# A change to a kernel

A Trainium2 kernel in Tile. Each change is traced through the code before it is run; then its result is given, and at the end why.

## The inputs

From the reference program:

~~~python
D_MODEL = 1024
BATCH = 1
SEQ = 512
DEPTH = 2
MIX_WIDTH = D_MODEL
SGU_CHUNK = 128
SGU_WIDTH = MIX_WIDTH // 2
SGU_GROUPS = 4
SGU_GROUP_DIM = SGU_WIDTH // SGU_GROUPS
ATT_WIDTH = MIX_WIDTH - SGU_WIDTH
ATT_HEAD_DIM = 64
ATT_HEADS = ATT_WIDTH // ATT_HEAD_DIM
IDX_HEADS = 4
IDX_HEAD_DIM = 64
TOPK_MAX = 256
ROPE_THETA = 500000.0
ROPE_FRACTION = 4
D_FF = 2816
Q_BLOCK = 128
RMS_EPS = 1e-6
N_MOD = 9
OFF_SGU_U = 0
OFF_SGU_V = OFF_SGU_U + SGU_WIDTH
OFF_Q = OFF_SGU_V + SGU_WIDTH
OFF_K = OFF_Q + ATT_WIDTH
OFF_V = OFF_K + ATT_WIDTH
OFF_IQ = OFF_V + ATT_WIDTH
OFF_IK = OFF_IQ + IDX_HEADS * IDX_HEAD_DIM
OFF_IW = OFF_IK + IDX_HEAD_DIM
PROJ_WIDTH = OFF_IW + IDX_HEADS
DEPTH_2 = 1
MEM_LEN = 256
HEAD_DIM = 64
LRU_WIDTH = D_MODEL // 2
LRU_BLOCKS = 8
LRU_BLOCK_W = LRU_WIDTH // LRU_BLOCKS
CONV_W = 4
LRU_C = 8.0
MOBA_HEADS = 4
MOBA_WIDTH = MOBA_HEADS * HEAD_DIM
MOBA_BLOCK = 256
MOBA_TOPK = 3
Q_CHUNK = 128
MEM_HEADS = 4
MEM_WIDTH = MEM_HEADS * HEAD_DIM
def setup_inputs(seed=0):
    out = dict(first_inputs(seed))
    for name, value in second_inputs(seed + 1).items():
        if name != "x":
            out[name + "_2"] = value
    return out
def setup_inputs(seed=0):
    import zlib
    import numpy as np
    out = dict(_drawn_inputs(seed))
    spreads = {}
    factors = {'ada_b': 2.798,
     'norm_ffn1': 8.0,
     'norm_mix': 5.538,
     'sgu_b': 8.0,
     'norm_ffn2': 8.0,
     'ffn1_norm_2': 6.474,
     'mix_norm_2': 4.797,
     'mem_norm_2': 8.0,
     'lru_conv_b_2': 10.167,
     'lru_a_b_2': 64.0,
     'lru_x_b_2': 45.988,
     'moba_q_norm_2': 27.766,
     'moba_k_norm_2': 24.904,
     'mem_q_norm_2': 8.0,
     'mem_k_norm_2': 8.0,
     'ffn2_norm_2': 21.596}
    for name, (base, spread) in spreads.items():
        noise = np.random.default_rng([zlib.crc32(name.encode()), seed]).standard_normal(out[name].shape)
        drawn = base * np.exp(spread * noise) if base else spread * noise
        out[name] = __import__('jax').numpy.asarray(drawn.astype(out[name].dtype))
    for name, factor in factors.items():
        out[name] = (out[name] * factor).astype(out[name].dtype)
    return out
~~~

## The kernel

This version passes the check below.

~~~python
from contextlib import ExitStack
import numpy as np
import concourse.bass as bass
import concourse.tile as tile
from concourse import mybir
from concourse._compat import with_exitstack
F32 = mybir.dt.float32
F32R = mybir.dt.float32r
I32 = mybir.dt.int32
AF = mybir.ActivationFunctionType
ALU = mybir.AluOpType
AX = mybir.AxisListType
L = 2
D = 1024
KD = D // 128
S = 512
NTB = S // 128
FF = 2816
KF = FF // 128
KH = KF // 2
HALF = S // 2
EPS = 1e-6
NEG = -3.0e38
GONE = -3.4e38
MAGIC = 12582912.0
PC = {}
_off = 0
for _n, _w in (
    ("ada_b", L * 72), ("norm_ffn1", L * 8), ("norm_mix", L * 8), ("norm_ffn2", L * 8),
    ("final_norm", 8), ("ffn1_norm_2", 8), ("mix_norm_2", 8), ("mem_norm_2", 8), ("ffn2_norm_2", 8),
    ("conv_w", 16), ("conv_b", 4), ("a_b", 4), ("x_b", 4), ("lam", 4),
    ("qn", 1), ("kn", 1), ("mqn", 1), ("mkn", 1), ("c", 8),
):
    PC[_n] = _off
    _off += _w
NPC = _off
CC = {}
_off = 0
for _n, _w in (("ident", 128), ("ones", 1), ("head", 2), ("invf", 1), ("sign", 1), ("halfpi", 1), ("zero", 1)):
    CC[_n] = _off
    _off += _w
NCC = _off
UNITS = ("iq", "k0", "k1", "q0", "q1", "v0", "v1", "va0", "va1", "u0", "u1")
UNITS2 = ("x0", "x1", "mk", "mq", "mv", "cq", "g0", "g1")
@with_exitstack
def body(ctx, tc, x_d, pos_d, pc_d, cst_d, cb_d, al_d, ada_d, f_in_d, f_out_d, iki_d, mix_d, sguw_d,
         sgub_d, mo_d, gate_d, mem_d, memw_d, mix2_d, out_d):
    nc = tc.nc
    PE, ACT, V, GP, SP = nc.tensor, nc.scalar, nc.vector, nc.gpsimd, nc.sync
    const = ctx.enter_context(tc.tile_pool(name="const", bufs=1))
    up = ctx.enter_context(tc.tile_pool(name="u", bufs=56))
    wp = ctx.enter_context(tc.tile_pool(name="w", bufs=2))
    sp = ctx.enter_context(tc.tile_pool(name="s", bufs=8))
    pp = ctx.enter_context(tc.tile_pool(name="ps", bufs=4, space=bass.MemoryType.PSUM))
    def U(dt=F32):
        return up.tile([128, 512], dt, tag="u", name="u")
    def PS():
        return pp.tile([128, 512], F32, tag="ps", name="ps")
    def PA():
        return pp.tile([128, 512], F32, tag="pa", name="pa")
    def pull(g, us):
        while us > 0:
            c = next(g, None)
            if c is None:
                return False
            us -= c
        return True
    def drain(g):
        pull(g, 1.0e9)
    def SM(n, tag="sm", bufs=4):
        return sp.tile([128, 16], F32, tag=tag, name="sm", bufs=bufs)[:, :n]
    def f(ap):
        return ap.bitcast(F32)
    cst = const.tile([128, NCC], F32, name="cst")
    pc = const.tile([128, NPC], F32, name="pc")
    ACT.dma_start(cst, cst_d)
    ACT.dma_start(pc, pc_d)
    def cc(name, w=1):
        return cst[:, CC[name]:CC[name] + w]
    def col(name, j=0, w=1):
        return pc[:, PC[name] + j:PC[name] + j + w]
    ident = cc("ident", 128)
    ones = cc("ones")
    xt = [up.tile([128, 512], F32, tag="u", name=f"x{k}") for k in range(KD)]
    for k in range(KD):
        SP.dma_start(xt[k], x_d[k])
    bg = []
    steps = []
    def run_bg(n):
        for _ in range(n):
            if bg:
                bg.pop(0)()
    half_done = []
    def run_step():
        if half_done:
            half_done.pop()()
        if steps:
            p = steps.pop(0)
            fn = ada_piece(*p) if isinstance(p, tuple) else p()
            if fn is not None:
                half_done.append(fn)
    last_load = [None]
    def load(src, dt=F32):
        t = U(dt)
        with tc.issue_after(last_load[0]):
            SP.dma_start(t, src)
        return t
    def wload(src, n, tag="", cap=2048):
        raw = wp.tile([128, 2048], F32, tag="raw", name="raw", bufs=3)
        last_load[0] = SP.dma_start(raw[:, :n], src).ins
        hi = wp.tile([128, cap], F32R, tag="hi" + tag, name="hi", bufs=2)
        ACT.copy(hi[:, :n], raw[:, :n])
        lo = wp.tile([128, cap], F32R, tag="lo" + tag, name="lo", bufs=2)
        V.tensor_tensor(lo[:, :n], raw[:, :n], f(hi[:, :n]), op=ALU.subtract)
        return hi[:, :n], lo[:, :n]
    def mm3(out, w, x, start, stop):
        PE.matmul(out, w[0], x[0], start=start, stop=False)
        PE.matmul(out, w[0], x[1], start=False, stop=False)
        PE.matmul(out, w[1], x[0], start=False, stop=stop)
    def split(src):
        hi = U(F32R)
        ACT.copy(hi, src)
        lo = U(F32R)
        V.tensor_tensor(lo, src, f(hi), op=ALU.subtract)
        return hi, lo
    def rsqrt(v, n, tag="nw"):
        y = SM(n, tag + "y")
        t = SM(n, tag + "t")
        a = SM(n, tag + "a")
        V.tensor_scalar(y.bitcast(I32), v.bitcast(I32), -0.5, 1597463007.0, op0=ALU.mult, op1=ALU.add)
        V.tensor_scalar(a, v, -0.5, None, op0=ALU.mult)
        cols = [slice(j, j + 1) for j in range(n)] if n <= 4 else [slice(0, n)]
        for _ in range(3):
            for j in cols:
                if n <= 4:
                    V.scalar_tensor_tensor(t[:, j], y[:, j], y[:, j], a[:, j], op0=ALU.mult, op1=ALU.mult)
                else:
                    V.tensor_tensor(t, y, y, op=ALU.mult)
                    V.tensor_tensor(t, t, a, op=ALU.mult)
            for j in cols:
                V.scalar_tensor_tensor(y[:, j], t[:, j], 1.5, y[:, j], op0=ALU.add, op1=ALU.mult)
        return y
    def bcast(out, c, n=128):
        PE.matmul(out, c.to_broadcast([128, n]), ident, start=True, stop=True)
    mods = {}
    cact = const.tile([128, 8], F32, name="cact")
    ACT.activation(cact, col("c", 0, 8), AF.Silu)
    def ada_piece(l, i):
        if i == 0:
            mods[l] = const.tile([128, 72], F32, name=f"mod{l}")
        first = l == 0 and i < 8
        if first:
            parts = [U() for _ in range(4)]
            for j in range(4):
                SP.dma_start(parts[j], ada_d[l, i, :, j * 512:(j + 1) * 512])
            ws = [parts[k // 2][:, (k % 2) * 256:(k % 2 + 1) * 256] for k in range(KD)]
        else:
            raw = wp.tile([128, 2048], F32, tag="raw", name="raw", bufs=3)
            SP.dma_start(raw, ada_d[l, i])
            ws = [raw[:, k * 256:(k + 1) * 256] for k in range(KD)]
        direct = 3 if first else 0
        acc = sp.tile([128, 256], F32, tag="acc", name="acc", bufs=2)
        for k in range(KD - direct):
            if k == 0:
                V.tensor_scalar(acc, ws[k], cact[:, 0:1], None, op0=ALU.mult)
            else:
                V.scalar_tensor_tensor(acc, ws[k], cact[:, k:k + 1], acc, op0=ALU.mult, op1=ALU.add)
        def columns():
            p = PA()
            for j in range(2):
                js = slice(j * 128, (j + 1) * 128)
                for k in range(KD - direct, KD):
                    PE.matmul(p[:, j:j + 1], ws[k][:, js], cact[:, k:k + 1], start=(k == KD - direct), stop=False)
                PE.matmul(p[:, j:j + 1], acc[:, js], ones, start=(direct == 0), stop=True)
            m = mods[l]
            if i < 8:
                dst = m[:, 0:16].rearrange("p (a b) -> p a b", a=2)[:, :, i]
                b = col("ada_b", l * 72, 16).rearrange("p (a b) -> p a b", a=2)[:, :, i]
            else:
                c0 = 16 + (i - 8) * 2
                dst = m[:, c0:c0 + 2]
                b = col("ada_b", l * 72 + c0, 2)
            V.tensor_tensor(dst, p[:, 0:2], b, op=ALU.add)
        return columns
    def comp(l, c):
        return mods[l][:, c * 8:(c + 1) * 8]
    h = [None] * KD
    class Norm:
        def __init__(self, gain, shift=None, gain2=None, xo=False):
            self.gain, self.shift, self.gain2 = gain, shift, gain2
            self.ss = U()
            self.ss2 = U() if gain2 is not None else None
            self.seen = set()
        def add(self, k, sl):
            first = sl.start not in self.seen
            self.seen.update(range(sl.start, sl.stop, HALF))
            for ss, g in ((self.ss, None), (self.ss2, self.gain2)):
                if ss is None:
                    continue
                kw = {} if g is None else {"scale": g[:, k:k + 1]}
                if first:
                    ACT.activation(ss[:, sl], xt[k][:, sl], AF.Square, **kw)
                else:
                    t = U()
                    ACT.activation(t[:, sl], xt[k][:, sl], AF.Square, **kw)
                    V.tensor_tensor(ss[:, sl], ss[:, sl], t[:, sl], op=ALU.add)
        def stats(self, sl):
            n = (sl.stop - sl.start) // 128
            p = PA()
            both = self.ss2 is not None
            for q, s_ in enumerate((self.ss, self.ss2) if both else (self.ss,)):
                for j in range(n):
                    t0 = sl.start + j * 128
                    PE.matmul(p[:, q * n + j:q * n + j + 1], s_[:, t0:t0 + 128], ones, start=True, stop=True)
            v = SM(2 * n, "nv")
            V.tensor_scalar(v[:, :n], p[:, :n], 1.0 / D, EPS, op0=ALU.mult, op1=ALU.add)
            y = rsqrt(v[:, :n], n)
            self.y1, self.y, self.n = None, y, n
            if both:
                v2 = v[:, n:2 * n]
                V.tensor_scalar(v2, p[:, n:2 * n], 1.0 / D, None, op0=ALU.mult)
                V.tensor_tensor(v2, v2, y, op=ALU.mult)
                V.tensor_tensor(v2, v2, y, op=ALU.mult)
                V.tensor_scalar(v2, v2, EPS, None, op0=ALU.add)
                y2 = rsqrt(v2, n, "nx")
                V.tensor_tensor(y2, y2, y, op=ALU.mult)
                self.y1, self.y = y, y2
        def spread(self):
            def one(y):
                R = PA()
                for j in range(self.n):
                    bcast(R[:, j * 128:(j + 1) * 128], y[:, j:j + 1])
                return R[:, :self.n * 128]
            self.R = one(self.y)
            self.R1 = None if self.y1 is None else one(self.y1)
        def apply(self, k, sl):
            y = U()[:, sl]
            V.scalar_tensor_tensor(y, xt[k][:, sl], self.gain[:, k:k + 1], self.R, op0=ALU.mult, op1=ALU.mult)
            hh, hl = h[k][0][:, sl], h[k][1][:, sl]
            if self.shift is None:
                ACT.copy(hh, y)
                V.tensor_tensor(hl, y, f(hh), op=ALU.subtract)
            else:
                b = self.shift[:, k:k + 1]
                ACT.activation(hh, y, AF.Identity, bias=b)
                V.scalar_tensor_tensor(hl, y, b, f(hh), op0=ALU.add, op1=ALU.subtract)
            if self.R1 is not None:
                V.scalar_tensor_tensor(xt[k][:, sl], xt[k][:, sl], self.gain2[:, k:k + 1], self.R1,
                                       op0=ALU.mult, op1=ALU.mult)
        def alloc(self):
            for k in range(KD):
                h[k] = (up.tile([128, 512], F32R, tag="u", name="hh"), up.tile([128, 512], F32R, tag="u", name="hl"))
    A, B, ALL = slice(0, HALF), slice(HALF, S), slice(0, S)
    def job(out, w, sl, ks=range(KD)):
        for k in ks:
            mm3(out[:, sl], w(k), (h[k][0][:, sl], h[k][1][:, sl]), k == 0, k == KD - 1)
            yield 0.65 * (sl.stop - sl.start) / S
    def fm(wt, m, width, base=0):
        hi, lo = wt
        return lambda k: (hi[:, k * width + base:k * width + base + m], lo[:, k * width + base:k * width + base + m])
    def outs(mo, w, sl, rhs, nk, upd, norm):
        p = PS()
        for k in range(nk):
            a, b = rhs(k)
            mm3(p[:, sl], w(k), (a[:, sl], b[:, sl]), k == 0, k == nk - 1)
            yield 0.65 * (sl.stop - sl.start) / S
        upd(mo, p, sl)
        if norm is not None:
            norm.add(mo, sl)
    def transition(tail, rhs, nk, upd, norm, mk_jobs):
        jobs = mk_jobs()
        for mo, w in tail:
            drain(outs(mo, w, A, rhs, nk, upd, norm))
        norm.alloc()
        def rest():
            for mo, w in tail:
                yield from outs(mo, w, B, rhs, nk, upd, norm)
        def start(sl):
            for k in range(KD):
                if k + 2 < KD:
                    norm.apply(k + 2, sl)
                for o, w in jobs:
                    mm3(o[:, sl], w(k), (h[k][0][:, sl], h[k][1][:, sl]), k == 0, k == KD - 1)
                    yield 0.325
        g = rest()
        pull(g, 2.2)
        norm.stats(A)
        pull(g, 3.2)
        norm.spread()
        norm.apply(0, A)
        norm.apply(1, A)
        drain(g)
        g = start(A)
        pull(g, 2.2)
        norm.stats(B)
        R = norm.R, norm.R1
        pull(g, 3.2)
        norm.spread()
        RB = norm.R, norm.R1
        norm.R, norm.R1 = R
        drain(g)
        norm.R, norm.R1 = RB
        norm.apply(0, B)
        norm.apply(1, B)
        drain(start(B))
        return jobs
    def ffn(idx, coef, norm_out, jobs, m0, next_jobs):
        act = {}
        def gate(m, pg, pu):
            t = U()
            ACT.activation(t, pg, AF.Silu)
            V.tensor_tensor(t, t, pu, op=ALU.mult)
            act[m] = split(t)
        for m in range(m0):
            gate(m, jobs[2 * m][0], jobs[2 * m + 1][0])
        def upd(mo, p, sl):
            cf = coef if isinstance(coef, float) else coef[:, mo:mo + 1]
            V.scalar_tensor_tensor(xt[mo][:, sl], p[:, sl], cf, xt[mo][:, sl], op0=ALU.mult, op1=ALU.add)
            if norm_out is None and last:
                SP.dma_start(out_d[mo], xt[mo])
        for half in range(2):
            last = half == 1
            for m in range(max(m0, half * KH), (half + 1) * KH):
                wt = wload(f_in_d[idx, m], 2048)
                pg, pu = PS(), PS()
                drain(job(pg, fm(wt, 128, 256, 0), ALL))
                drain(job(pu, fm(wt, 128, 256, 128), ALL))
                gate(m, pg, pu)
                run_step()
            def rhs(k, half=half):
                return act[half * KH + k]
            def weights(mo):
                return fm(wload(f_out_d[idx, half, mo], KH * 128, "o", KH * 128), 128, 128)
            split_tail = last and norm_out is not None
            for mo in range(KD - 2 if split_tail else KD):
                drain(outs(mo, weights(mo), ALL, rhs, KH, upd, norm_out if last else None))
                run_step()
            if split_tail:
                return transition([(mo, weights(mo)) for mo in (KD - 2, KD - 1)], rhs, KH, upd, norm_out, next_jobs)
        return None
    def ffn_jobs(idx, n=2):
        def make():
            jobs = []
            for m in range(n):
                wt = wload(f_in_d[idx, m], 2048)
                jobs += [(PS(), fm(wt, 128, 256, 0)), (PS(), fm(wt, 128, 256, 128))]
            return jobs
        return make
    def mix_units(li, part, half_cols):
        wt = wload(mo_d[li, part, half_cols], 1024, "o", KH * 128)
        return [fm(wt, 128, 256, j * 128) for j in range(2)]
    def mix_upd(coef):
        def upd(mo, p, sl):
            cf = coef if isinstance(coef, float) else coef[:, mo:mo + 1]
            V.scalar_tensor_tensor(xt[mo][:, sl], p[:, sl], cf, xt[mo][:, sl], op0=ALU.mult, op1=ALU.add)
        return upd
    def mix_out_a(li, ca, coef):
        upd = mix_upd(coef)
        for i in range(4):
            for j, w in enumerate(mix_units(li, 0, i)):
                yield from outs(2 * i + j, w, ALL, lambda k: ca[k], 4, upd, None)
    def mix_out_b(li, cat, coef, norm_out, next_jobs):
        upd = mix_upd(coef)
        for i in range(2):
            for j, w in enumerate(mix_units(li, 1, i)):
                drain(outs(2 * i + j, w, ALL, lambda k: cat[k], 4, upd, norm_out))
        tail = [(2 * i + j, w) for i in (2, 3) for j, w in enumerate(mix_units(li, 1, i))]
        return transition(tail, lambda k: cat[k], 4, upd, norm_out, next_jobs)
    def attention(blocks, cat, fill, per):
        items = [(qb, i, hd) for qb, heads in enumerate(blocks) for i, hd in enumerate(heads)]
        st = {}
        sums = {}
        o = {}
        late = []
        def score(n):
            qb, i, (qa, ka, width, bias, scale, va) = items[n]
            if i == 0:
                sums[qb] = SM(8, "sums")
            s_ = PA()
            PE.matmul(s_[:, :width], qa, ka, start=True, stop=True)
            p = U()
            mx = SM(1, "mx")
            if bias is not None:
                V.tensor_tensor_reduce(out=p[:, :width], in0=s_[:, :width], in1=bias, scale=1.0, scalar=GONE,
                                       op0=ALU.add, op1=ALU.max, accum_out=mx)
                src = p
            else:
                V.tensor_reduce(out=mx, in_=s_[:, :width], axis=AX.X, op=ALU.max)
                src = s_
            nm = SM(1, "nm")
            V.tensor_scalar(nm, mx, -scale, None, op0=ALU.mult)
            ACT.activation(p[:, :width], src[:, :width], AF.Exp, bias=nm, scale=scale,
                           accum_out=sums[qb][:, i:i + 1])
            st[n] = p
        def turn(n):
            width = items[n][2][2]
            p = st[n]
            t = PA()
            for b in range(width // 128):
                PE.transpose(t[:, b * 128:(b + 1) * 128], p[:, b * 128:(b + 1) * 128], ident)
            pt = U()
            if n % 2:
                ACT.copy(pt[:, :width], t[:, :width])
            else:
                V.tensor_copy(pt[:, :width], t[:, :width])
            st[n] = pt
        def gather(n):
            qb, i, (qa, ka, width, bias, scale, va) = items[n]
            if i == 0:
                o[qb] = PS()
            pt = st.pop(n)
            nk = width // 128
            for b in range(nk):
                PE.matmul(o[qb][:, i * 64:(i + 1) * 64], pt[:, b * 128:(b + 1) * 128], va(b),
                          start=(b == 0), stop=(b == nk - 1))
            if i == 7:
                rs = SM(8, "rs")
                V.reciprocal(rs, sums[qb])
                on = U()
                V.tensor_tensor(on.rearrange("p (h d) -> p h d", h=8), o[qb].rearrange("p (h d) -> p h d", h=8),
                                rs.unsqueeze(2).to_broadcast([128, 8, 64]), op=ALU.mult)
                late.append((n + 2, qb, on))
        def close(qb, on):
            t = PS()
            qs = slice(qb * 128, (qb + 1) * 128)
            for j in range(4):
                PE.transpose(t[:, j * 128:(j + 1) * 128], on[:, j * 128:(j + 1) * 128], ident)
            for j in range(4):
                tj = t[:, j * 128:(j + 1) * 128]
                ACT.copy(cat[j][0][:, qs], tj)
                V.tensor_tensor(cat[j][1][:, qs], tj, f(cat[j][0][:, qs]), op=ALU.subtract)
        N = len(items)
        for n in range(N + 6):
            if n < N:
                score(n)
            pull(fill, per)
            if 2 <= n < N + 2:
                turn(n - 2)
            if 4 <= n < N + 4:
                gather(n - 4)
            while late and late[0][0] <= n - 4:
                _, qb, on = late.pop(0)
                close(qb, on)
        for _, qb, on in late:
            close(qb, on)
        drain(fill)
    cb = const.tile([128, 512], F32, name="cb")
    cos_t = const.tile([128, 512], F32, name="cos")
    sin_t = const.tile([128, 512], F32, name="sin")
    def rope_tables():
        GP.dma_start(cb, cb_d)
        pi = up.tile([128, 512], I32, tag="u", name="pi")
        GP.dma_start(pi, pos_d.to_broadcast([128, 512]))
        ang = U()
        V.tensor_copy(ang, pi)
        V.tensor_scalar(ang, ang, cc("invf"), None, op0=ALU.mult)
        n = U()
        V.tensor_scalar(n, ang, float(1.0 / (2.0 * np.pi)), MAGIC, op0=ALU.mult, op1=ALU.add)
        V.tensor_scalar(n, n, -MAGIC, None, op0=ALU.add)
        rest = 2.0 * np.pi
        for bits in (5, 13, 20, None):
            c = float(np.float32(rest)) if bits is None else float(np.floor(rest * 2.0 ** bits) / 2.0 ** bits)
            rest -= c
            V.scalar_tensor_tensor(ang, n, -c, ang, op0=ALU.mult, op1=ALU.add)
        lim = float(np.nextafter(np.float32(np.pi), np.float32(0)))
        V.tensor_scalar(ang, ang, lim, -lim, op0=ALU.min, op1=ALU.max)
        ACT.activation(sin_t, ang, AF.Sin)
        V.tensor_scalar(sin_t, sin_t, cc("sign"), None, op0=ALU.mult)
        a = U()
        ACT.activation(a, ang, AF.Abs)
        ACT.activation(cos_t, a, AF.Sin, bias=cc("halfpi"), scale=-1.0)
    SHUF = [*range(8, 16), *range(0, 8), *range(16, 32)]
    def rope(p, m=128):
        xf = U()
        ACT.copy(xf[:m], p[:m])
        sh = U()
        V.stream_shuffle(sh[:m], xf[:m], SHUF)
        V.tensor_tensor(sh[:m], sh[:m], sin_t[:m], op=ALU.mult)
        V.tensor_tensor(xf[:m], xf[:m], cos_t[:m], op=ALU.mult)
        V.tensor_tensor(xf[:m], xf[:m], sh[:m], op=ALU.add)
        return xf
    def tok_major(wts, width):
        ps = [PS() for _ in range(NTB)]
        nu = len(wts)
        per = KD // nu
        for i, get in enumerate(wts):
            hi, lo = get()
            for tb in range(NTB):
                for kk in range(per):
                    k = i * per + kk
                    ts_ = slice(tb * 128, (tb + 1) * 128)
                    hw, lw = hi[:, kk * width:(kk + 1) * width], lo[:, kk * width:(kk + 1) * width]
                    hh, hl = h[k][0][:, ts_], h[k][1][:, ts_]
                    o = ps[tb][:, :width]
                    PE.matmul(o, hh, hw, start=(k == 0), stop=False)
                    PE.matmul(o, hh, lw, start=False, stop=False)
                    PE.matmul(o, hl, hw, start=False, stop=(k == KD - 1))
                run_bg(1)
        return ps
    def fm_pair(src):
        wt = wload(src, 2048)
        r = []
        for j in range(2):
            p = PS()
            drain(job(p, fm(wt, 128, 256, j * 128), ALL))
            yield p
            run_bg(3)
    def unit(l, name):
        return mix_d[l, UNITS.index(name)]
    def mix_jobs(l):
        def make():
            wk = wload(iki_d[l], KD * 68)
            wq = wload(unit(l, "iq"), 2048)
            return [(PS()[:68], fm(wk, 68, 68)), (PS(), fm(wq, 128, 256)), (PS(), fm(wq, 128, 256, 128))]
        return make
    def token_mix(l, jobs, norm_out, coef, next_jobs):
        pk = jobs[0][0]
        raw = U()
        ACT.copy(raw[:68], pk)
        pw = PA()
        for tb in range(NTB):
            PE.matmul(pw[:, tb * 4:tb * 4 + 4], raw[:68, tb * 128:(tb + 1) * 128], ident[:68, 64:68],
                      start=True, stop=True)
        wi = SM(16, "wi")
        V.tensor_copy(wi, pw[:, :16])
        ki = rope(raw, 64)
        GP.dma_start(ki[64:128], ki[0:64])
        iq = [rope(jobs[1 + j][0]) for j in range(2)]
        score = [None] * NTB
        def idx_block(qb):
            width = (qb + 1) * 128
            sc = up.tile([128, 512], F32, tag="u", name="score")
            score[qb] = sc
            for hd in range(4):
                r = (hd % 2) * 64
                p = PA()
                PE.matmul(p[:, :width], iq[hd // 2][r:r + 64, qb * 128:(qb + 1) * 128], ki[r:r + 64, :width],
                          start=True, stop=True)
                t = U()
                ACT.activation(t[:, :width], p[:, :width], AF.Relu)
                prev = cb[:, 384 - qb * 128:512] if hd == 0 else sc[:, :width]
                V.scalar_tensor_tensor(sc[:, :width], t[:, :width], wi[:, qb * 4 + hd:qb * 4 + hd + 1], prev,
                                       op0=ALU.mult, op1=ALU.add)
        def topk(qb):
            width = (qb + 1) * 128
            sc = score[qb]
            m8 = SM(8, "m8")
            V.max(out=m8, in_=sc[:, :width])
            V.match_replace(out=sc[:, :width], in_to_replace=m8, in_values=sc[:, :width], imm_value=GONE)
        def bias(qb):
            width = (qb + 1) * 128
            sc = score[qb]
            V.tensor_scalar(sc[:, :width], sc[:, :width], 0.5 * (NEG + GONE), -1.0e30, op0=ALU.is_gt, op1=ALU.mult)
        kt, qt = [], []
        for i, n in enumerate(("k0", "k1", "q0", "q1")):
            for p in fm_pair(unit(l, n)):
                (kt if i < 2 else qt).append(rope(p))
            if i < 3:
                idx_block(i + 1)
                bg.extend([lambda qb=i + 1: topk(qb)] * 16)
                bg.append(lambda qb=i + 1: bias(qb))
        vt = []
        for p in tok_major([lambda n=n: wload(unit(l, n), 2048) for n in ("v0", "v1")], 512):
            t = U()
            ACT.copy(t, p)
            vt.append(t)
        va = []
        for p in tok_major([lambda n=n: wload(unit(l, n), 2048) for n in ("va0", "va1")], 512):
            t = U()
            ACT.activation(t, p, AF.Gelu)
            va.append(t)
        sw = load(sguw_d[l])
        GP.affine_select(out=sw, in_=sw, pattern=[[0, 4], [1, 128]], compare_op=ALU.is_ge, fill=0.0, base=0,
                         channel_multiplier=-1)
        sb = load(sgub_d[l].to_broadcast([128, 512]))
        gu = []
        for n in ("u0", "u1"):
            for p in fm_pair(unit(l, n)):
                t = U()
                ACT.activation(t, p, AF.Gelu)
                gu.append(t)
        ca = []
        for g in range(4):
            p = PS()
            for n in range(NTB):
                PE.matmul(p[:, n * 128:(n + 1) * 128], va[n][:, g * 128:(g + 1) * 128],
                          sw[:, g * 128:(g + 1) * 128], start=True, stop=True)
            t = U()
            V.tensor_tensor(t.rearrange("p (n t) -> p n t", n=4), p.rearrange("p (n t) -> p n t", n=4),
                            sb[:, g * 128:(g + 1) * 128].unsqueeze(1).to_broadcast([128, 4, 128]), op=ALU.add)
            V.tensor_tensor(t, t, gu[g], op=ALU.mult)
            ca.append(split(t))
        run_bg(len(bg))
        cat = [(U(F32R), U(F32R)) for _ in range(4)]
        blocks = []
        for qb in range(NTB):
            width = (qb + 1) * 128
            heads = []
            for hd in range(8):
                r = (hd % 2) * 64
                b = cb[:, 384:512] if qb == 0 else score[qb][:, :width]
                heads.append((qt[hd // 2][r:r + 64, qb * 128:(qb + 1) * 128], kt[hd // 2][r:r + 64, :width], width, b,
                              0.125, lambda kb, hd=hd: vt[kb][:, hd * 64:(hd + 1) * 64]))
            blocks.append(heads)
        attention(blocks, cat, mix_out_a(l, ca, coef), 0.6)
        return mix_out_b(l, cat, coef, norm_out, next_jobs)
    def head_norm(p, n_tok, gain, out):
        nt = n_tok // 128
        raw = U()
        ACT.copy(raw[:, :n_tok], p)
        sq = U()
        ACT.activation(sq[:, :n_tok], p, AF.Square)
        yield
        s_ = PA()
        for tb in range(nt):
            PE.matmul(s_[:, tb * 2:tb * 2 + 2], sq[:, tb * 128:(tb + 1) * 128], cc("head", 2), start=True, stop=True)
        v = SM(2 * nt, "hv")
        V.tensor_scalar(v, s_[:, :2 * nt], 1.0 / 64, EPS, op0=ALU.mult, op1=ALU.add)
        y = rsqrt(v, 2 * nt, "hn")
        V.tensor_copy(sq[:, :n_tok].rearrange("p (j d) -> p j d", d=64),
                      y.unsqueeze(2).to_broadcast([128, 2 * nt, 64]))
        yield
        R = PA()
        for tb in range(nt):
            PE.matmul(R[:, tb * 128:(tb + 1) * 128], sq[:, tb * 128:(tb + 1) * 128], ident, start=True, stop=True)
        V.scalar_tensor_tensor(out, raw[:, :n_tok], gain, R[:, :n_tok], op0=ALU.mult, op1=ALU.mult)
    mem_t = {}
    def mem_steps():
        NM = 256
        mt, mh, w = [], [], {}
        m = {}
        def chunk(k):
            return mt[k // 2][:, (k % 2) * NM:(k % 2 + 1) * NM]
        def fetch():
            mt.extend(load(mem_d[j]) for j in range(4))
            ss = U()[:, :NM]
            for k in range(KD):
                if k == 0:
                    ACT.activation(ss, chunk(k), AF.Square)
                else:
                    t = U()[:, :NM]
                    ACT.activation(t, chunk(k), AF.Square)
                    V.tensor_tensor(ss, ss, t, op=ALU.add)
            m["ss"] = ss
        def stats():
            p = PA()
            for j in range(2):
                PE.matmul(p[:, j:j + 1], m["ss"][:, j * 128:(j + 1) * 128], ones, start=True, stop=True)
            v = SM(2, "nv")
            V.tensor_scalar(v, p[:, :2], 1.0 / D, EPS, op0=ALU.mult, op1=ALU.add)
            m["y"] = rsqrt(v, 2, "mw")
        def apply():
            R = PA()
            for j in range(2):
                bcast(R[:, j * 128:(j + 1) * 128], m["y"][:, j:j + 1])
            mh.extend((U(F32R), U(F32R)) for _ in range(4))
            for k in range(KD):
                sl = slice((k % 2) * NM, (k % 2 + 1) * NM)
                t = U()[:, :NM]
                V.scalar_tensor_tensor(t, chunk(k), col("mem_norm_2", k), R[:, :NM], op0=ALU.mult, op1=ALU.mult)
                ACT.copy(mh[k // 2][0][:, sl], t)
                V.tensor_tensor(mh[k // 2][1][:, sl], t, f(mh[k // 2][0][:, sl]), op=ALU.subtract)
        def x(k):
            o = (k % 2) * NM
            return mh[k // 2][0][:, o:o + NM], mh[k // 2][1][:, o:o + NM]
        mem_t["k"], mem_t["v"] = mk, mv = U(), U()
        stage = [None, None]
        def keys(j):
            def go():
                if j == 0:
                    m["w"] = wload(memw_d[0], 2048)
                def products():
                    p = PA()
                    wj = fm(m["w"], 128, 256, j * 128)
                    for k in range(KD):
                        mm3(p[:, :NM], wj(k), x(k), k == 0, k == KD - 1)
                    stage[j] = head_norm(p[:, :NM], NM, col("mkn"), mk[:, j * NM:(j + 1) * NM])
                    next(stage[j])
                return products
            return go
        def keys_norm(i):
            def go():
                for g in stage:
                    next(g, None)
            return go
        def values(tb):
            def go():
                if tb == 0:
                    m["w"] = wload(memw_d[1], 2048)
                def products():
                    p = PA()
                    wv = m["w"]
                    for k in range(KD):
                        xh, xl = x(k)
                        ts_ = slice(tb * 128, (tb + 1) * 128)
                        ww = (wv[0][:, k * 256:(k + 1) * 256], wv[1][:, k * 256:(k + 1) * 256])
                        PE.matmul(p[:, :256], xh[:, ts_], ww[0], start=(k == 0), stop=False)
                        PE.matmul(p[:, :256], xh[:, ts_], ww[1], start=False, stop=False)
                        PE.matmul(p[:, :256], xl[:, ts_], ww[0], start=False, stop=(k == KD - 1))
                    ACT.copy(mv[:, tb * 256:(tb + 1) * 256], p[:, :256])
                return products
            return go
        return [fetch, stats, apply, keys(0), keys(1), values(0), keys_norm(0), values(1), keys_norm(1)]
    def unit2(name):
        return mix2_d[UNITS2.index(name)]
    def mix2_jobs():
        w0 = wload(unit2("x0"), 2048)
        return [(PS(), fm(w0, 128, 256)), (PS(), fm(w0, 128, 256, 128))]
    def mix_2(jobs, norm_out, next_jobs):
        gw = [load(gate_d[i]) for i in range(2)]
        sm = SM(4, "lsp")
        z = SM(4, "lz")
        e = SM(4, "le")
        s2 = SM(4, "ls")
        V.tensor_scalar(z, col("lam", 0, 4), -1.0, None, op0=ALU.mult)
        ACT.activation(e, z, AF.Abs)
        ACT.activation(e, e, AF.Exp, scale=-1.0)
        V.tensor_scalar(sm, e, 2.0, None, op0=ALU.add)
        V.reciprocal(sm, sm)
        V.tensor_tensor(e, e, sm, op=ALU.mult)
        V.tensor_tensor(s2, e, e, op=ALU.mult)
        V.tensor_scalar(sm, s2, 1.0 / 17, 1.0 / 15, op0=ALU.mult, op1=ALU.add)
        for d in (13, 11, 9, 7, 5, 3, 1):
            V.tensor_tensor(sm, sm, s2, op=ALU.mult)
            V.tensor_scalar(sm, sm, 1.0 / d, None, op0=ALU.add)
        V.tensor_tensor(sm, sm, e, op=ALU.mult)
        V.tensor_scalar(sm, sm, 2.0, None, op0=ALU.mult)
        V.tensor_scalar(z, z, 0.0, None, op0=ALU.max)
        V.tensor_tensor(sm, sm, z, op=ALU.add)
        V.tensor_scalar(sm, sm, -4.0, None, op0=ALU.mult)
        qg = SM(2, "qg")
        V.tensor_scalar(qg[:, 0:1], col("qn"), 0.125, None, op0=ALU.mult)
        V.tensor_scalar(qg[:, 1:2], col("mqn"), 0.125, None, op0=ALU.mult)
        lru = [None] * 4
        xb = [None] * 4
        gr = [None] * 4
        def conv(c, p):
            x = U()
            ACT.copy(x, p)
            y = U()
            cw = [col("conv_w", c * 4 + j) for j in range(4)]
            V.tensor_scalar(y, x, cw[3], col("conv_b", c), op0=ALU.mult, op1=ALU.add)
            for j in range(3):
                d = 3 - j
                V.scalar_tensor_tensor(y[:, d:], x[:, :S - d], cw[j], y[:, d:], op0=ALU.mult, op1=ALU.add)
            xb[c] = y
        def gates(c):
            y = xb[c]
            pr, pi = PA(), PA()
            PE.matmul(pr, gw[0][:, c * 128:(c + 1) * 128], y, start=True, stop=True)
            PE.matmul(pi, gw[1][:, c * 128:(c + 1) * 128], y, start=True, stop=True)
            r = U()
            ACT.activation(r, pr, AF.Sigmoid, bias=col("a_b", c))
            g = U()
            ACT.activation(g, pi, AF.Sigmoid, bias=col("x_b", c))
            V.tensor_tensor(y, y, g, op=ALU.mult)
            ACT.activation(r, r, AF.Tanh, scale=sm[:, c:c + 1])
            gr[c] = r, g
        def scan(c):
            y, (r, g) = xb[c], gr[c]
            rec = U()
            V.tensor_scalar(rec, r, -1.0, 1.0, op0=ALU.mult, op1=ALU.add)
            V.reciprocal(rec, rec)
            V.scalar_tensor_tensor(g, r, 1.0, rec, op0=ALU.add, op1=ALU.mult)
            ACT.activation(r, r, AF.Sqrt, scale=-4.0)
            V.tensor_tensor(r, r, rec, op=ALU.mult)
            V.memset(r[:, 0:1], 1.0)
            V.tensor_tensor(y, y, r, op=ALU.mult)
            V.tensor_tensor_scan(rec, g, y, 0.0, ALU.mult, ALU.add)
            lru[c] = rec
        for c in range(2):
            conv(c, jobs[c][0])
        for j, p in enumerate(fm_pair(unit2("x1"))):
            conv(2 + j, p)
            gates(j)
        mk = [up.tile([128, 512], F32, tag="u", name="mk2") for _ in range(2)]
        mq = [up.tile([128, 512], F32, tag="u", name="mq2") for _ in range(2)]
        cq = [up.tile([128, 512], F32, tag="u", name="cq2") for _ in range(2)]
        mv = []
        live = []
        def beat(new=None):
            for g in list(live):
                if next(g, 0) == 0:
                    live.remove(g)
            if new is not None:
                next(new)
                live.append(new)
        for j, p in enumerate(fm_pair(unit2("mk"))):
            beat(head_norm(p, S, col("kn"), mk[j]))
            gates(2 + j)
        for j, p in enumerate(fm_pair(unit2("mq"))):
            beat(head_norm(p, S, qg[:, 0:1], mq[j]))
            scan(j)
        for j, p in enumerate(fm_pair(unit2("cq"))):
            beat(head_norm(p, S, qg[:, 1:2], cq[j]))
            scan(2 + j)
        beat()
        for p in tok_major([lambda: wload(unit2("mv"), 2048)], 256):
            t = U()
            ACT.copy(t[:, :256], p[:, :256])
            mv.append(t)
        while live:
            beat()
        ca = []
        c = 0
        for n in ("g0", "g1"):
            for p in fm_pair(unit2(n)):
                t = U()
                ACT.activation(t, p, AF.Gelu_apprx_tanh)
                V.tensor_tensor(t, t, lru[c], op=ALU.mult)
                ca.append(split(t))
                c += 1
        al = [load(al_d[i]) for i in range(4)]
        cat = [(U(F32R), U(F32R)) for _ in range(4)]
        blocks = []
        for qb in range(NTB):
            width = (qb + 1) * 128
            qs = slice(qb * 128, (qb + 1) * 128)
            heads = []
            for hd in range(4):
                r = (hd % 2) * 64
                heads.append((mq[hd // 2][r:r + 64, qs], mk[hd // 2][r:r + 64, :width], width,
                              al[hd][:, 384 - qb * 128:512], 1.0, lambda kb, hd=hd: mv[kb][:, hd * 64:(hd + 1) * 64]))
            for hd in range(4):
                r = (hd % 2) * 64
                heads.append((cq[hd // 2][r:r + 64, qs], mem_t["k"][r:r + 64, (hd // 2) * 256:(hd // 2 + 1) * 256], 256,
                              None, 1.0,
                              lambda kb, hd=hd: mem_t["v"][:, kb * 256 + hd * 64:kb * 256 + (hd + 1) * 64]))
            blocks.append(heads)
        attention(blocks, cat, mix_out_a(2, ca, 1.0), 0.6)
        return mix_out_b(2, cat, 1.0, norm_out, next_jobs)
    def gains(l, which, c):
        g = const.tile([128, 8], F32, name=f"g{l}{which}")
        V.scalar_tensor_tensor(g, comp(l, c), 1.0, col(which, l * 8, 8), op0=ALU.add, op1=ALU.mult)
        return g
    def halved(l, c):
        g = const.tile([128, 8], F32, name=f"hc{l}{c}")
        V.tensor_scalar(g, comp(l, c), 0.5, None, op0=ALU.mult)
        return g
    def first_phase():
        gs = const.tile([128, 8], F32, name="gs0")
        n = Norm(gs, None)
        for k in range(KD):
            n.add(k, ALL)
        n.stats(ALL)
        n.spread()
        xr = []
        for k in range(KD):
            xr.append(U())
            V.tensor_tensor(xr[k], xt[k], n.R, op=ALU.mult)
        n.alloc()
        NP = 3
        jobs = []
        pieces = [ada_piece(0, 0)]
        for k in range(KD):
            if k + 1 < KD:
                pieces.append(ada_piece(0, k + 1))
            pieces[k]()
            if k < 2:
                wt = wload(f_in_d[0, k], 2048)
                jobs += [(PS(), fm(wt, 128, 256, 0)), (PS(), fm(wt, 128, 256, 128))]
            elif k == 2:
                raw = wp.tile([128, 2048], F32, tag="raw", name="raw", bufs=3)
                SP.dma_start(raw, f_in_d[0, k])
                wt = [split(raw[:, j * 512:(j + 1) * 512]) for j in range(4)]
                for b in range(2):
                    jobs.append((PA(), lambda kk, b=b: tuple(
                        t[:, (kk % 2) * 256 + b * 128:(kk % 2) * 256 + (b + 1) * 128] for t in wt[kk // 2])))
            V.scalar_tensor_tensor(gs[:, k:k + 1], comp(0, 1)[:, k:k + 1], 1.0, col("norm_ffn1", k),
                                   op0=ALU.add, op1=ALU.mult)
            t = U()
            V.tensor_scalar(t, xr[k], gs[:, k:k + 1], comp(0, 0)[:, k:k + 1], op0=ALU.mult, op1=ALU.add)
            ACT.copy(h[k][0], t)
            V.tensor_tensor(h[k][1], t, f(h[k][0]), op=ALU.subtract)
            for i, (o, w) in enumerate(jobs):
                for kk in ([k] if k > i // 2 else range(k + 1)):
                    mm3(o, w(kk), h[kk], kk == 0, kk == KD - 1)
        return jobs
    steps.extend([(0, i) for i in range(8, 36)] + [(1, i) for i in range(36)])
    def need(l, c):
        last = (l, 7 if c < 2 else 11 + (c - 2) * 4)
        while steps and isinstance(steps[0], tuple) and steps[0] <= last:
            run_step()
        if half_done:
            half_done.pop()()
    class LateNorm(Norm):
        def __init__(self, mk, **kw):
            Norm.__init__(self, None, **kw)
            self.mk = mk
        def stats(self, sl):
            if self.gain is None:
                self.gain, self.shift = self.mk()
            Norm.stats(self, sl)
    class Coef:
        def __init__(self, l, c, half):
            self.l, self.c, self.half, self.v = l, c, half, None
        def __getitem__(self, ix):
            if self.v is None:
                need(self.l, self.c)
                self.v = halved(self.l, self.c) if self.half else comp(self.l, self.c)
            return self.v[ix]
    def mod_norm(l, which, c):
        def mk():
            need(l, c + 1)
            return gains(l, which, c + 1), comp(l, c)
        return LateNorm(mk)
    jobs = first_phase()
    rope_tables()
    for l in range(L):
        n_mix = mod_norm(l, "norm_mix", 3)
        jobs = ffn(2 * l, Coef(l, 2, True), n_mix, jobs, 3 if l == 0 else 2, mix_jobs(l))
        n_f2 = mod_norm(l, "norm_ffn2", 6)
        jobs = token_mix(l, jobs, n_f2, Coef(l, 5, False), ffn_jobs(2 * l + 1))
        if l == 0:
            norm = mod_norm(1, "norm_ffn1", 0)
        else:
            g = const.tile([128, 8], F32, name="gfin")
            V.tensor_tensor(g, col("final_norm", 0, 8), col("ffn1_norm_2", 0, 8), op=ALU.mult)
            norm = Norm(g, None, gain2=col("final_norm", 0, 8))
        jobs = ffn(2 * l + 1, Coef(l, 8, True), norm, jobs, 2, ffn_jobs(2 * l + 2))
    n_mix = Norm(col("mix_norm_2", 0, 8))
    steps.extend(mem_steps())
    jobs = ffn(4, 0.5, n_mix, jobs, 2, mix2_jobs)
    n_f2 = Norm(col("ffn2_norm_2", 0, 8))
    jobs = mix_2(jobs, n_f2, ffn_jobs(5))
    ffn(5, 0.5, None, jobs, 2, None)
def _cols(a, n):
    return np.ascontiguousarray(a).reshape(-1, n, 128).transpose(2, 0, 1).reshape(128, -1)
def _fm(w):
    return w.reshape(KD, 128, -1).transpose(1, 0, 2).reshape(128, -1)
def _constants():
    f4 = np.float32
    cst = np.zeros((128, NCC), f4)
    p = np.arange(128)
    cst[:, CC["ident"]:CC["ident"] + 128] = np.eye(128)
    cst[:, CC["ones"]] = 1.0
    cst[:64, CC["head"]] = 1.0
    cst[64:, CC["head"] + 1] = 1.0
    inv = f4(500000.0) ** (-np.arange(0, 16, 2, dtype=f4) / f4(16))
    d = p % 64
    rot = d < 16
    cst[rot, CC["invf"]] = inv[d[rot] % 8]
    cst[:, CC["sign"]] = np.where(d < 8, -1.0, 1.0)
    cst[:, CC["halfpi"]] = np.pi / 2
    dist = p[:, None] - np.arange(S)[None, :] + (S - 128)
    cb = np.where(dist >= 0, 0.0, NEG).astype(f4)
    al = np.stack([np.where(dist >= 0, -(2.0 ** (-2.0 * (i + 1))) * dist, -1.0e30) for i in range(4)]).astype(f4)
    return cst, cb, al
def kernel(**inputs):
    import concourse.bacc as _bacc
    from concourse.bass_utils import run_bass_kernel_spmd as _run
    v = {k: np.asarray(a) for k, a in inputs.items()}
    cst, cb, al = _constants()
    pc = [None] * 0
    for name, a, n in (
        ("ada_b", v["ada_b"], 72), ("norm_ffn1", v["norm_ffn1"], 8), ("norm_mix", v["norm_mix"], 8),
        ("norm_ffn2", v["norm_ffn2"], 8), ("final_norm", v["final_norm"], 8), ("ffn1_norm_2", v["ffn1_norm_2"], 8),
        ("mix_norm_2", v["mix_norm_2"], 8), ("mem_norm_2", v["mem_norm_2"], 8), ("ffn2_norm_2", v["ffn2_norm_2"], 8),
        ("conv_w", v["lru_conv_w_2"].reshape(4, 4, 128).transpose(1, 0, 2), 16), ("conv_b", v["lru_conv_b_2"], 4),
        ("a_b", v["lru_a_b_2"], 4), ("x_b", v["lru_x_b_2"], 4), ("lam", v["lru_lambda_2"], 4),
        ("qn", np.tile(v["moba_q_norm_2"], 2), 1), ("kn", np.tile(v["moba_k_norm_2"], 2), 1),
        ("mqn", np.tile(v["mem_q_norm_2"], 2), 1), ("mkn", np.tile(v["mem_k_norm_2"], 2), 1), ("c", v["c"], 8),
    ):
        pc.append(_cols(a, n))
    pc = np.concatenate(pc, axis=1)
    def ada(w):
        w = w.reshape(KD, 128, 9, 4, 2, 128)
        a = w[:, :, 0:2].reshape(KD, 128, 2, 8, 128).transpose(3, 1, 0, 2, 4).reshape(8, 128, 2048)
        b = w[:, :, 2:].transpose(2, 3, 1, 0, 4, 5).reshape(28, 128, 2048)
        return np.concatenate([a, b])
    def f_in(w):
        return w.reshape(KD, 128, 2, KF, 128).transpose(3, 1, 0, 2, 4).reshape(KF, 128, 2048)
    def f_out(w):
        return w.reshape(2, KH, 128, KD, 128).transpose(0, 3, 2, 1, 4).reshape(2, KD, 128, KH * 128)
    def pair(w, c0):
        return _fm(w[:, c0:c0 + 256])
    def tokm(w, c0, j):
        return w[j * 512:(j + 1) * 512, c0:c0 + 512].reshape(4, 128, 512).transpose(1, 0, 2).reshape(128, 2048)
    def units(w):
        return np.stack([
            pair(w, 2560), pair(w, 1536), pair(w, 1792), pair(w, 1024), pair(w, 1280),
            tokm(w, 2048, 0), tokm(w, 2048, 1), tokm(w, 512, 0), tokm(w, 512, 1), pair(w, 0), pair(w, 256)])
    w1, w2 = v["mix_w_in"], v["w_in_2"][0]
    gates = np.zeros((2, 2, 64, 4, 2, 64), np.float32)
    for i, n in enumerate(("lru_a_w_2", "lru_x_w_2")):
        for e in range(2):
            gates[i, e, :, :, e] = v[n][0].reshape(4, 2, 64, 64)[:, e].transpose(1, 0, 2)
    gates = gates.reshape(2, 128, 512)
    f_ws = [(v["ffn1_w_in"][0], v["ffn1_w_out"][0]), (v["ffn2_w_in"][0], v["ffn2_w_out"][0]),
            (v["ffn1_w_in"][1], v["ffn1_w_out"][1]), (v["ffn2_w_in"][1], v["ffn2_w_out"][1]),
            (v["ffn1_w_in_2"][0], v["ffn1_w_out_2"][0]), (v["ffn2_w_in_2"][0], v["ffn2_w_out_2"][0])]
    mow = [v["mix_w_out"][0], v["mix_w_out"][1], v["w_out_2"][0]]
    arrays = {
        "x": v["x"][0].T.reshape(KD, 128, S),
        "positions": v["positions"],
        "pc": pc,
        "cst": cst,
        "cb": cb,
        "al": al,
        "ada": np.stack([ada(w) for w in v["ada_w"]]),
        "f_in": np.stack([f_in(a) for a, _ in f_ws]),
        "f_out": np.stack([f_out(b) for _, b in f_ws]),
        "iki": np.stack([_fm(w[:, 2816:2884]) for w in w1]),
        "mix": np.stack([units(w) for w in w1]),
        "sguw": v["sgu_w"].transpose(0, 3, 1, 2).reshape(L, 128, 512),
        "sgub": v["sgu_b"].reshape(L, 1, 512),
        "mo": np.stack([w.reshape(2, 4, 128, 4, 256).transpose(0, 3, 2, 1, 4).reshape(2, 4, 128, 1024) for w in mow]),
        "gate": gates,
        "mem": v["mem_2"][0].T.reshape(4, 2, 128, 256).transpose(0, 2, 1, 3).reshape(4, 128, 512),
        "memw": np.stack([_fm(v["mem_w_kv_2"][0][:, i * 256:(i + 1) * 256]) for i in range(2)]),
        "mix2": np.stack([_fm(w2[:, c0:c0 + 256]) for c0 in (0, 256, 1280, 1024, 1536, 1792, 512, 768)]),
    }
    nc = _bacc.Bacc("TRN2", target_bir_lowering=False, num_devices=1)
    feed, args = {}, []
    for name, a in arrays.items():
        a = np.ascontiguousarray(a)
        feed[f"in_{name}_dram"] = a
        args.append(nc.dram_tensor(f"in_{name}_dram", a.shape, mybir.dt.from_np(a.dtype), kind="ExternalInput").ap())
    args.append(nc.dram_tensor("out_0_dram", (KD, 128, S), F32, kind="ExternalOutput").ap())
    with tile.TileContext(nc) as tc:
        body(tc, *args)
    r = _run(nc, [feed], core_ids=[0])
    got = r.results[0]["out_0_dram"]
    return np.ascontiguousarray(got.reshape(D, S).T).reshape(1, S, D)
~~~

## The check

Each version is built for the chip and then run in the instruction-level simulator with its race detector on. The run must end, and the outputs must be finite and agree with the reference within bounds. A version can fail by a data race, a semaphore race, a deadlock, NaN or inf, wrong values, a read of memory that it has not written, or a refusal by the build. The simulator fills memory that was never written with NaN and refuses most reads of bytes that still belong to an earlier tile. Tile gives a tile its slot at its first write; tiles of one tag take their slots in the order in which the code first writes them, while other ready work may be reordered; a deadlock over slots is found when the kernel is built.

## Change 1, to the kernel above

~~~diff
--- before.py
+++ after.py
@@ -48,7 +48,7 @@
     nc = tc.nc
     PE, ACT, V, GP, SP = nc.tensor, nc.scalar, nc.vector, nc.gpsimd, nc.sync
     const = ctx.enter_context(tc.tile_pool(name="const", bufs=1))
-    up = ctx.enter_context(tc.tile_pool(name="u", bufs=56))
+    up = ctx.enter_context(tc.tile_pool(name="u", bufs=52))
     wp = ctx.enter_context(tc.tile_pool(name="w", bufs=2))
     sp = ctx.enter_context(tc.tile_pool(name="s", bufs=8))
     pp = ctx.enter_context(tc.tile_pool(name="ps", bufs=4, space=bass.MemoryType.PSUM))
@@ -150,7 +150,7 @@
             mods[l] = const.tile([128, 72], F32, name=f"mod{l}")
         first = l == 0 and i < 8
         if first:
-            parts = [U() for _ in range(4)]
+            parts = [wp.tile([128,512],F32,tag="ad",name="ad",bufs=4) for _ in range(4)]
             for j in range(4):
                 SP.dma_start(parts[j], ada_d[l, i, :, j * 512:(j + 1) * 512])
             ws = [parts[k // 2][:, (k % 2) * 256:(k % 2 + 1) * 256] for k in range(KD)]
~~~

### Trace

1. Hunk 1 cuts the "u" pool from 56 to 52 slots of `[128, 512]` F32, 2048 bytes per partition each. Hunk 2 moves the four `parts` of `ada_piece` for l == 0, i < 8 from "u" to a new tag "ad" in pool `wp`, `bufs=4`, same shape and dtype. The DMA, VectorE and TensorE reads are unaltered.

2. Space: 56·2048 = 114688 bytes before; 52·2048 + 4·2048 = 114688 after. The sum is the same, and the SBUF operands stay legal.

3. Does the single set of four "ad" slots lock up? `pieces.append(ada_piece(0, k + 1))` precedes `pieces[k]()`. At k = 0, piece 1's four DMAs want slots that piece 0 holds. parts[0] and parts[1] are read by VectorE for chunks 0 to 3; parts[2] holds 4 and 5, parts[3] holds 6 and 7, and 5 to 7 are read only by `columns()`. Those matmuls need piece 0's data, `cact`, `acc` and a "pa" tile, nothing of piece 1. They are ready work and can go ahead of the blocked DMAs. `acc` has two slots, so acc(1) does not collide with acc(0). At k = 3 and at k = 6 (piece 7, the last) the same holds; two long-lived "pa" job tiles from k = 2 leave two slots for `columns`. Overlap is lost, but no cycle forms.

4. First phase in "u": `xt` 8, `xr` 8, `h` 16, eight split tiles at k == 2, one `t`: 41. The old parts no longer count. This fits 52.

5. Ordinary `ffn`: xt 8 + h 16 + 22 activation tiles = 46, and the last gate's `t` makes 47. In `transition` the old h has gone: xt 8 + act 22 + new h 16 + at most ss and ss2 = 48, with short-lived `t` and `y`. Fits.

6. `ffn(4)` carries `mem_steps` too. Base xt + h = 24. After gate(4), act is 10; `apply` holds mt 4 and mh 8, so 46, plus `t` 47; mt then frees. After gate(6): 24 + 14 + 8 = 46; keys(0) products add raw and sq: 48. Gate(7) peaks at 51 and settles at 50; keys(1) products add two: exactly 52. Does gate(8)'s `t` then wait for ever?

7. Raw frees only after `mk` is written, and mk is a later first write in "u", so it cannot help. The eight mh tiles can. Their remaining readers are the values(0) and values(1) matmuls, which write "pa", not "u". The "pa" order is keys0, keys1, values0, s_0, s_1, values1. Both key tiles free once raw1 and sq1 are written. Even with values0 held because `mv` is blocked, s_0, s_1 and values1 fit in the other three of four slots. The weights come from `m["w"]`, loaded at values(0); one further "hi" slot serves w8 and w9. Thus values(1) can run early, and mh frees 8, leaving 44.

8. From 44: gate(8) 46, mv 47, gate(9) 49, gate(10) peaks at 49 + 3 = 52 and settles at 51. The fit is exact. Old 56 slots also relied on this reordering: before gate(9) 55 were held, and `t`, hi, lo needed 58. Second half: 24 + mk, mv + 20 + 3 = 49; transition 8 + 22 + 16 + 2 + ss = 49 plus temporaries, which recycle.

9. `token_mix`: before h dies, xt 8, h 16, score 3, kt and qt 4, vt 4, va 4, sw, sb, gu 4 = 45. Attention: 8 + 3 + 4 + 4 + ca 8 + cat 8 = 35 plus about eight pipeline tiles. `mix_2`: 24 + gw 2 + mem 2 + xb 4 + gates 8 + two raw/sq pairs 4 = 44; at the end of the g pairs, 24 + mem 2 + mk, mq, cq 6 + mv 4 + lru 1 + ca 6 + 3 = 46. All fit.

10. Data hazards: reused "ad" slots are covered by the tile releases, which depend on every accessor, and each part is wholly written by its DMA before `ws` is read. No semaphore is written by hand.

11. Weighing: the riskiest place is the exact fill of 52 in `mem_steps`, closed by `PE.matmul(p[:, :256], xl[:, ts_], ww[0], ...)`, which needs no "u" slot and frees mh. The new "ad" access is closed by `columns()` not depending on the next piece. A pass is forecast, with a slot deadlock as the remaining risk.

Verdict before the run: it passes the check (chance of passing: 80 in 100).

### Result

The version passed the check.

## Why change 1 passed

A near version deadlocked:

~~~text
DeadlockException: Deadlock detected!
Tile u_15941 (needed by I-15942, InstActivation from kernel.py::612) is waiting for a slot of tag 'u' (without tag= or offset=, a tile's tag is its name) of pool 'u' (bufs=47); all of that tag's slots are held by hh_15006, hh_15008, hh_15010, hh_15012, hh_15014, hh_15016, hh_15018, hh_15020, hl_15007, hl_15009, hl_15011, hl_15013, hl_15015, hl_15017, hl_15019, hl_15021, u_15486, u_15488, u_15493, u_15495, u_15556, u_15558, u_15650, u_15652, u_15735, u_15737, u_15742, u_15743, u_15744, u_15745, u_15746, u_15747, u_15748, u_15749, u_15841, u_15843, u_15910, u_15912, u_15939, x0_74, x1_75, x2_76, [cut]
[cut]
~~~

From that version to this one:

~~~diff
--- before.py
+++ after.py
@@ -49,5 +49,5 @@
     PE, ACT, V, GP, SP = nc.tensor, nc.scalar, nc.vector, nc.gpsimd, nc.sync
     const = ctx.enter_context(tc.tile_pool(name="const", bufs=1))
-    up = ctx.enter_context(tc.tile_pool(name="u", bufs=47))
+    up = ctx.enter_context(tc.tile_pool(name="u", bufs=52))
     wp = ctx.enter_context(tc.tile_pool(name="w", bufs=2))
     sp = ctx.enter_context(tc.tile_pool(name="s", bufs=8))
@@ -151,5 +151,5 @@
         first = l == 0 and i < 8
         if first:
-            parts = [wp.tile([128,512],F32,tag="ad",name="ad",bufs=8) for _ in range(4)]
+            parts = [wp.tile([128,512],F32,tag="ad",name="ad",bufs=4) for _ in range(4)]
             for j in range(4):
                 SP.dma_start(parts[j], ada_d[l, i, :, j * 512:(j + 1) * 512])
~~~

The tightest place is `mem_steps` inside `ffn(4)`, and `bufs=52` keeps it right.

The near version's message says that all 47 slots are held. Its list, cut after `x2`, shows `hh` and `hl` (16) and 23 "u" tiles, which with x0 to x7 (8) make 47. By the order of their numbers those 23 are 14 `act` tiles from gates 0 to 6, the eight `mh` tiles (u_15742 to u_15749) and `raw` of the first `head_norm` (u_15939). The waiting u_15941, needed by an `InstActivation`, is then `sq`, the 48th: line 612, which the message gives, is `ACT.activation(sq[:, :n_tok], p, AF.Square)` in `head_norm`. The message does not name the other roles.

At 47 slots nothing frees. `mh` must stay until `values(1)`, whose "pa" tile is first written after the `s_` tile of `keys_norm(0)`. That tile needs the unwritten `sq`. `act` waits for the output matmuls.

With 52 slots both `raw`/`sq` pairs are written, filling 52 after gate 7. The `values` matmuls need no "u" slot, so they free the eight `mh` tiles, and the count falls to 44. Gate 10 then reaches 52 again.

The deciding rule, first writes in code order within a tag, is a stated rule of the check. The cut from `bufs=8` to `bufs=4` for "ad" plays no part in that message; its four slots hold because `columns()` never depends on the next piece.

On a chip. No chip run of this version is shown, and a pass in the simulator leaves that open.

The trace in hindsight. Steps 6 to 8 decided it. Step 6 reaches 46, then 48 with `raw` and `sq` of `keys(0)`; the near version stopped with 47 held and one tile wanted, which agrees. Step 7 finds the release of `mh` through the `values` matmuls, and step 8's 44, 46, 47, 49, peak 52, 51 recount correctly, as do the 55 and 58 for the old pool without that release. Steps 2, 4 and 5 also recount. Step 9 is false in one count: `fm_pair` yields two tiles per unit, so `kt` and `qt` hold four each, eight in all, where it counts 4. Its 45 is 49 and its 35 is 39, or about 47 with the pipeline tiles, so both still fit 52 and the forecast stands. The pass settles the doubts about the exact fill and the single "ad" set. How few slots between 48 and 51 would still build was not run.

To carry over. When a shared Tile pool is made smaller, count the held slots at each first write in code order, and for a tile that must free space, check that its last readers need no slot, in any tag, queued behind the blocked write.
